# A change to a kernel

A Trainium2 kernel in raw Bass. Each change is traced through the code before it is run; then its result is given, and at the end why.

## The inputs

From the reference program:

~~~python
D_MODEL = 1024
BATCH = 1
SEQ = 512
DEPTH = 1
GRID_W = 64
HEAD_DIM_A = 128
N_Q_HEADS_A = 8
N_KV_HEADS_A = 2
ROPE_THETA = 10000.0
Q_BLOCK = 128
HEAD_DIM_B = 64
N_HEADS_PER_DIL = 4
DIL_PAIRS = ((128, 1), (512, 4), (2048, 16))
N_HEADS_B = N_HEADS_PER_DIL * len(DIL_PAIRS)
BAND_BLOCK = 64
N_REL_BUCKETS = 32
REL_MAX_DIST = 1024
D_FF = 4 * D_MODEL
D_PLE = 256
NORM_EPS = 1e-6
NEG_INF = -1e30
SPLIT_SIZES = (
    N_Q_HEADS_A * HEAD_DIM_A,
    N_KV_HEADS_A * HEAD_DIM_A,
    N_KV_HEADS_A * HEAD_DIM_A,
    N_HEADS_B * HEAD_DIM_B,
    N_HEADS_B * HEAD_DIM_B,
    N_HEADS_B * HEAD_DIM_B,
    D_MODEL,
    D_MODEL,
)
D_IN_PROJ = sum(SPLIT_SIZES)
MEM_LEN = 256
RET_HEADS = 4
RET_HEAD_DIM = 128
RET_WIDTH = RET_HEADS * RET_HEAD_DIM
DIFF_HEADS = 4
DIFF_HALF_DIM = 64
DIFF_V_DIM = 2 * DIFF_HALF_DIM
DIFF_WIDTH = DIFF_HEADS * DIFF_V_DIM
MIX_WIDTH = RET_WIDTH + DIFF_WIDTH
IN_COLS = 4 * RET_WIDTH + 3 * DIFF_WIDTH
MEM_HEADS = 4
D_FF_2 = 2816
EPS = 1e-6
def setup_inputs(seed=0):
    out = dict(first_inputs(seed))
    for name, value in second_inputs(seed + 1).items():
        if name != "x":
            out[name + "_2"] = value
    return out
def setup_inputs(seed=0):
    import zlib
    import numpy as np
    out = dict(_drawn_inputs(seed))
    spreads = {}
    factors = {'norm_mix_g': 6.079,
     'b_gate': 8.0,
     'q_norm_g': 8.0,
     'k_norm_g': 8.0,
     'norm_ple_g': 7.14,
     'norm_ffn1_2': 5.686,
     'ret_norm_2': 8.0,
     'diff_q_norm_2': 8.0,
     'diff_k_norm_2': 8.0,
     'diff_norm_2': 8.0,
     'norm_mem_q_2': 8.0,
     'norm_mem_kv_2': 8.0,
     'mem_q_norm_2': 8.0,
     'mem_k_norm_2': 8.0,
     'norm_ffn2_2': 8.0,
     'norm_out_2': 2.88}
    for name, (base, spread) in spreads.items():
        noise = np.random.default_rng([zlib.crc32(name.encode()), seed]).standard_normal(out[name].shape)
        drawn = base * np.exp(spread * noise) if base else spread * noise
        out[name] = __import__('jax').numpy.asarray(drawn.astype(out[name].dtype))
    for name, factor in factors.items():
        out[name] = (out[name] * factor).astype(out[name].dtype)
    return out
~~~

## The kernel

This version passes the check below. Parts that the changes do not touch are left out, as marked.

~~~python
import itertools
import math
import numpy as np
S = 512
DM = 1024
KT = DM // 128
MEM = 256
EPS = 1e-6
NEG = -1e30
LAM_INIT = 0.8 - 0.6
GAINS = ["norm_mix_g", "norm_mlp_g", "norm_ple_g", "final_norm_g", "norm_ffn1_2", "norm_mix_2",
         "norm_mem_q_2", "norm_mem_kv_2", "norm_ffn2_2", "norm_out_2"]
# ... lines 13 to 19 left out
NCOLS = _at
# ... lines 21 to 85 left out
    def mark(self, *events):
        self.count += self.by
        for event in events:
            EVENTS[event] = (self, self.count)
        return self.handle, self.by
# ... lines 91 to 93 left out
    def wait_ge(self, *events):
        for event in events:
            if event is None or self.dry:
                continue
            signal, value = EVENTS[alias.get(event, event)]
            if self.passed.get(signal, 0) < value:
                self.passed[signal] = value
                self.eng.wait_ge(signal.handle, value)
# ... lines 102 to 104 left out
    def then_inc(self, *args):
        return self
# ... lines 107 to 110 left out
        self.ap, self.after, self.free, self.slots, self.i = ap, after, ("free", name), None, 0
# ... lines 112 to 128 left out
    def take(self):
        i = self.free()[0][1]
        del self.idle[i]
        self.made[0] += 1
        use = Use((self.name, self.made[0]), self.slots[i], self.ends[i])
        use.i, use.slots, self.ends[i] = i, self, use.free
        return use
# ... lines 136 to 170 left out
PE, ACT, DVE, POOL = range(4)
# ... lines 172 to 179 left out
LENGTHS = {
# ... lines 181 to 186 left out
    "b_turn_lo": ((ACT, 1.2), (DVE, 1.4)), "b_pv": ((PE, 1.6),), "b_out": ((DVE, .7),), "b_done": ((ACT, .6), (DVE, .7)),
    "rope": ((DVE, .7), (ACT, 1.2)), "rope_turn": ((DVE, 2.1),), "rope_mean": ((PE, .4),), "rope_rms": ((ACT, .7), (DVE, .4)),
    "rope_add": ((DVE, .7),), "rope_out": ((ACT, .6), (DVE, .7)), "va": ((ACT, 1.6),), "va_lo": ((DVE, 1.8),),
    "a_s": ((PE, .7),), "a_max": ((DVE, .7), (ACT, .6)), "a_div": ((DVE, .15), (ACT, 1.22)), "a_div_v": ((DVE, 1.05),), "a_turn": ((PE, .44),), "a_split": ((ACT, .6), (DVE, .7)),
    "a_pv": ((PE, 2.7),), "a_out": ((ACT, .6), (DVE, .7)), "gz": ((DVE, .7),), "mix": ((ACT, 1.2), (DVE, 2.1)),
    "mix_lo": ((ACT, .6), (DVE, .7)), "add_x": ((DVE, .7),), "rows": ((ACT, .6),), "rows_lo": ((DVE, .75),),
    "relu": ((DVE, .7), (ACT, 1.2)), "act_lo": ((DVE, .7),), "silu": ((DVE, .7), (ACT, .6), (POOL, 1.4)), "swi": ((DVE, .7), (ACT, .6)),
    "p_rows": ((ACT, .6),), "ple": ((DVE, .7), (ACT, .6)), "ple_add": ((DVE, 1.4),), "two": ((DVE, 1.4), (ACT, 1.8), (DVE, 2.1)),
    "x_final": ((DVE, .75),), "df": ((DVE, .7), (ACT, .6)), "df_mean": ((PE, 1.27),), "df_rms": ((ACT, 1.8), (DVE, 1.4)),
    "df_out": ((DVE, .7),), "df_lo": ((ACT, .6), (DVE, .7)), "rf": ((DVE, .7),), "rf_lo": ((ACT, .6), (DVE, .7)), "rg": ((DVE, .7),),
    "dv": ((ACT, 1.6),), "dv_lo": ((DVE, 1.8),), "rv": ((DVE, 2.4), (ACT, 3.4)), "rv_lo": ((DVE, 1.4),), "silu_r": ((ACT, .6),),
    "hn": ((ACT, 1.2),), "hn_mean": ((PE, 1.27),), "hn_rms": ((ACT, 1.8), (DVE, 1.4)), "hn_out": ((DVE, 1.),), "hn_lo": ((ACT, .6), (DVE, .7)),
    "d_s": lambda j, i, *a: ((PE, .4 + .33 * i),), "d_map": lambda j, i, *a: ((DVE, .6 + .27 * i), (ACT, .6 + .2 * i)),
    "d_r": ((DVE, .4),), "d_scale": lambda j, i, *a: ((ACT, .3 + .1 * i),), "d_scale_v": lambda j, i, *a: ((DVE, .2 + .08 * i),), "d_sub": lambda j, i, *a: ((DVE, .27 + .14 * i),), "d_turn": lambda j, i, *a: ((PE, .11 + .11 * i),),
    "d_lo": lambda j, i, *a: ((ACT, .3 + .1 * i), (DVE, .3 + .13 * i)),
    "d_pv": ((PE, 1.8),), "r_s": lambda j, i, *a: ((PE, .68 - .17 * i),), "r_dec": lambda j, i, *a: ((DVE, .7 - .13 * i),),
    "r_lo": lambda j, i, *a: ((ACT, .6 - .1 * i), (DVE, .7 - .13 * i)), "r_pv": ((PE, 1.8),),
    "mem_rows": ((ACT, .4),), "mem_lo": ((DVE, .43),), "mk": ((DVE, .43), (ACT, .4)), "mk_mean": ((PE, 1.27),), "mk_rms": ((ACT, 1.2), (DVE, .9)),
    "mk_out": ((DVE, .9),), "mk_lo": ((ACT, .8), (DVE, .9)), "vm": ((ACT, .8),), "vm_lo": ((DVE, .9),), "mq": ((DVE, .7), (ACT, .6)),
# ... lines 206 to 212 stand in the diff
        self.hi, self.lo = (key, "h"), (key, "l")
class Panel:
    def __init__(self, i, off, spec, ops, use, n, first, blocks, low):
        self.i, self.off, self.spec, self.ops, self.use, self.n, self.first = i, off, spec, ops, use, n, first
        self.blocks, self.low, self.ncol = blocks, low, len(spec[3])
        self.width = spec[2] * self.ncol
        if i < 2:
            self.cuts = [slice(0, 256), slice(256, 512), slice(512, 1024)]
        elif low == "dma":
            self.cuts = [slice(0, self.width)]
        else:
            self.cuts = [slice(o, min(o + 512, self.width)) for o in range(0, self.width, 512)]
        self.done, self.landed = ("used", i), ("raw", i)
    def piece(self, k):
        return next(c for c, cut in enumerate(self.cuts) if k * self.ncol < cut.stop)
def build(nc, d):
# ... lines 229 to 236 left out
    O_W, O_G, O_U, O_T, O_R, O_S, O_K = 0, 32, 36, 40, 56, 60, 64
    O_X, O_A, O_B, O_C, O_D, O_E = 70, 86, 118, 150, 182, 214
# ... lines 239 to 241 left out
    ALL = Slots("bank", banks)
    FIL, JOB = (Slots("bank", banks, ids, ALL) for ids in (range(4), range(4, 8)))
    NW = 4
    wh_t = [at(f"wh{i}", [128, 1024], O_W + 8 * i, F32R) for i in range(NW)]
    wl_t = [at(f"wl{i}", [128, 1024], O_W + 8 * i + 4, F32R) for i in range(NW)]
    raw_t = [at(f"raw{i}", [128, 1024], O_W + 8 * i + 4) for i in range(NW)]
    T = Slots("tmp", [at(f"tmp{i}", [128, 512], o) for i, o in enumerate([O_T + 2 * i for i in range(6)] + [O_U, O_U + 2])])
    rsq_t = [at(f"rsq{i}", [128, 512], O_T + 12 + 2 * i) for i in range(2)]
# ... lines 250 to 254 left out
    cols_t = at("cols_sb", [128, NCOLS], O_K + 2.75)
# ... lines 256 to 258 left out
    mat_r = at("m1024r", [128, 128], O_K, F32R)[:, :]
# ... lines 260 to 276 left out
    HALF = slice(0, 256), slice(256, 512)
# ... lines 278 to 280 left out
    xs = x_t[:, :].rearrange("p (k n) -> p k n", k=KT)
    plan, panels, jobs = [], [], []
    clock = [0.0] * 4
    began = [0.0]
    orders = [[], [], []]
    taken = [[], [], []]
    def mark(*events):
        placed.update((event, began[0]) for event in events)
    def fit(engine, length):
        when = began[0]
        for start, end in taken[engine - 1]:
# ... lines 292 to 297 left out
    def put(name, *args):
        plan.append((name, args))
        lengths = LENGTHS.get(name, ())
        lengths = lengths(*args) if callable(lengths) else lengths
        first = {}
        for engine, length in lengths:
            if engine == PE:
                clock[PE] = began[0] = max(clock[PE], began[0]) + length
            else:
                when = fit(engine, length)
                first.setdefault(engine, when)
                began[0] = when + length
            began[0] += .1
        for engine in (ACT, DVE, POOL):
            orders[engine - 1].append((first.get(engine, began[0]), len(plan), name, args))
        mark((name,) + tuple(itertools.takewhile(lambda a: isinstance(a, int), args)))
        if args and isinstance(args[0], Panel):
            mark(("evicted", args[0].i))
        if args and isinstance(args[0], Norm):
            mark((name, args[0].key))
        if name in ("rows_lo", "act_lo", "hn_lo"):
            mark(*[("made", a.key) for a in args if isinstance(a, Tile)])
        for use in LAST_READ.get(name, lambda *args: ())(*args):
            use.slots.idle[use.i] = began[0]
    def spawn(job, after=0.0, rank=1):
# ... lines 323 to 339 left out
        began[0] = clock[PE]
# ... lines 341 to 349 left out
    def take(name, ks, n0, ops, use, n=512, ncol=128, first=True, blocks=None, low="vector"):
        ks = list(ks)
        cols = n0 if isinstance(n0, np.ndarray) else np.arange(n0, n0 + ncol)
        off = panels[-1].off + 128 * panels[-1].width if panels else 0
        panels.append(Panel(len(panels), off, (name, ks, len(ks), cols), ops, use, n, first, blocks, low))
        return panels[-1]
# ... lines 356 to 375 left out
    def side_by_side(specs, cut):
        ps = []
        for name, ks, n0, ops, ring, job in specs:
# ... lines 379 to 387 left out
    def panel(name, ks, n0, ops, ring, job=None, after=0, **kw):
# ... lines 389 to 403 left out
    class Norm:
# ... lines 405 to 408 left out
        def square(self, k, src, after, scale=None):
# ... lines 410 to 413 left out
        def add(self, k):
# ... lines 415 to 427 left out
    h1 = Tiles("h1", O_A, KT)
    n1 = Norm("n1", who="vector")
    QO, KO, VO, QB, KB_, VB, GA, GB = 0, 1024, 1280, 1536, 2304, 3072, 3840, 4864
# ... lines 431 to 441 left out
    OFFS = (0, NX0, NX0 + NX1)
# ... lines 443 to 472 left out
    def qk_local(pr, g, i):
        def job(p):
            yield [("rms", "n1"), (T, 1)]
            t = T.take()
            put("qkb", p, pr, g, i, t)
            yield
            put("qkb_lo", pr, g, i, t)
        return job
# ... lines 481 to 601 left out
    def mix(nb):
        def job(p):
            yield [("gz", 0, nb), ("gz", 1, nb)]
            put("mix", p, nb, zs[0, nb], zs[1, nb], ybs[nb])
            yield [mixed[nb].after]
            put("mix_lo", nb, zs[0, nb])
            mark(("made", mixed[nb].key))
# ... lines 609 to 624 stand in the diff
    put("load", 3)
    for k in range(KT):
        began[0] = 3 + 1.7 * k
        put("row1", k)
        if k in (0, 1, 3):
            for i in range(2):
                put("piece", i, (0, 1, None, 2)[k])
    for k in range(KT):
        clock[PE] = max(clock[PE], placed["row1", k]) + 1.36
        put("mm1", k)
        if k == 3:
            put("prep", 2, 0)
    put("prep", 2, 1)
    for i in (4,):
        put("load", i)
    put("prep", 3, 0)
    put("prep", 3, 1)
    for k in range(KT):
        began[0] = placed["row1", k]
# ... lines 644 to 693 left out
    for nb in range(6):
        gates(nb)
    for nb in range(KT):
# ... lines 697 to 704 left out
    def residual(scale, nb, then=None):
# ... lines 706 to 724 left out
    for nb in range(KT):
# ... lines 726 to 728 left out
        def __init__(self, tag, h, n_hidden, w2, scale, hidden, after, last=None):
# ... lines 730 to 816 left out
    for nb in range(KT):
# ... lines 818 to 827 left out
        n4b.bank = ALL.take()
# ... lines 829 to 833 left out
        for nb in range(KT):
# ... lines 835 to 867 left out
        after = F2
# ... lines 869 to 926 left out
    def tok_panel(name, n0, ops, job, blocks, low="vector"):
# ... lines 928 to 935 left out
    def head_norm(key, b, gain, dst, gate=None):
# ... lines 937 to 1015 left out
    def load_mem():
        yield [(MR, KT), (SA, 1)]
        mem_raw.extend(MR.take() for _ in range(KT))
        put("load_mem")
        began[0] = clock[PE] + 5
# ... lines 1021 to 1180 left out
    for nb in range(4):
# ... lines 1182 to 1187 left out
    for nb in range(4):
# ... lines 1189 to 1191 left out
    for nb in range(4):
# ... lines 1193 to 1196 left out
    for nb in range(4, KT):
# ... lines 1198 to 1200 left out
    last_bank, last_use, last_u, x_before = [], [], [], {}
    def last_sum(nb, now):
        yield [(T, 1), (SA, 0 if nb else 1)]
        nz.square(nb, x[nb], now)
        nz.add(nb)
        put("x_gain", nb)
    def last_halves(w2, ks, acts):
        idle((ALL, 8), (U, 1), (R, 1))
        ps = [take(w2, ks, 128 * nb, acts, [ALL.take(), ALL.take()]) for nb in range(KT - 3, KT)]
        sq = {}
        last_bank.extend(ALL.take() for _ in range(2))
        last_use.append(R.take())
        last_u.append(U.take())
        for nb in range(KT - 3, KT):
            x_before[nb] = x_now(nb)
        over = []
        def end(h):
# ... lines 1218 to 1228 stand in the diff
                idle((T, 1))
                put("mm_half", p.i, h)
                clock[PE] += 3 * p.spec[2] * .12
# ... lines 1232 to 1244 stand in the diff
    while jobs:
        beat()
        clock[PE] += .1
    landed, cast, added = ([Signal(f"{n}{i}", 16) for i in range(NW)] for n in ("landed", "cast", "added"))
    pieces = [[Signal(f"piece{i}_{c}", 16) for c in range(3)] for i in range(2)]
    loaded = {}
    def load_signal(name):
        if name not in loaded:
            loaded[name] = Signal("loaded_" + name, 16)
        return loaded[name]
    banked = Signal("banked")
    rounded, computed = Signal("rounded"), Signal("act_computed")
    rest_left, evicted = Signal("rest_left"), Signal("dve_computed")
    rest_left_g, summed = Signal("rest_left_g"), Signal("pool_computed")
    def source(p):
        return d["wts"][p.off:p.off + 128 * p.width].rearrange("(p n) -> p n", p=128)
    def tensor(e, gate):
# ... lines 1262 to 1273 left out
        def three(use, out, lh, ll, rh, rl, after_h=(), after_l=()):
# ... lines 1275 to 1324 left out
        def mean_mm(norm):
            use, n = norm.bank, norm.n
            gate.wait_ge((norm.key, "mean_h"), ("mat_r",))
            mm(use, use.ap[:, 0:n], mat_r, rsqr_t[0][:, 0:n])
            gate.wait_ge((norm.key, "mean_l"))
            mm(use, use.ap[:, 0:n], mat_r, rsqr_t[1][:, 0:n]).then_inc(*banked.mark((norm.key, "mean")))
        def table(bs):
            gate.wait_ge(("tables",))
            for n, gs in enumerate(((0,), (1, 2))):
                use = bs[n]
                for g in gs:
                    at_, cols = OFFS[g], NX1 if g else NX0
# ... lines 1337 to 1405 left out
        def rope_mean(key, s, use, j):
            gate.wait_ge((key, "sq"), ("mats",))
# ... lines 1408 to 1427 left out
        def feature_mean(key, s, use, m="m128"):
            gate.wait_ge((key, "sq"))
# ... lines 1430 to 1457 left out
        def ret_scores(j, i, use):
            q, k = feats["rq", j], feats["rk", j]
            n, qs_, ks = 512 - 128 * i, slice(128 * i, 512), slice(128 * i, 128 * i + 128)
# ... lines 1461 to 1463 left out
            mm(use, use.ap[:, 0:n], k.l[:, ks], q.h[:, qs_]).then_inc(*banked.mark(("r_s", j, i)))
# ... lines 1465 to 1494 left out
        def last_mean(h, t):
            use = last_bank[h]
            gate.wait_ge(("half_sum", h, 1))
            mm(use, use.ap[:, 0:256], mat_r.bitcast(F32), nz.sum.ap[:, HALF[h]])
            gate.wait_ge(("half_sq", KT - 1, h))
            mm(use, use.ap[:, 0:256], mat_r.bitcast(F32), t.ap[:, 0:256]).then_inc(*banked.mark(("last_mean", h), t.free))
        steps = {"warm": warm, "mm": panel_part, "mm1": first_two, "mm_half": token_half, "mean_mm": mean_mm, "table": table,
# ... lines 1502 to 1507 left out
        for name, args in plan:
            if name in steps:
                steps[name](*args)
    def scalar(e, gate):
# ... lines 1512 to 1517 left out
        def copy(out, in_, **kw):
            return e.activation(out, in_, FN.Copy, **kw)
        def square(out, in_, **kw):
            return e.activation(out, in_, FN.Square, **kw)
        def rsqrt(key, v, ln, y2):
            k = v.shape[0]
            tables(EXP)
            gate.wait_ge(("mats",))
            e.activation(ln, v, FN.Ln, bias=eps_c[0:k, :]).then_inc(*computed.mark((key, "ln")))
            gate.wait_ge((key, "ln"))
# ... lines 1528 to 1533 stand in the diff
            p = panels[i]
            gate.wait_ge(("raw", i, c))
            copy(wh_t[i][:, p.cuts[c]], raw_t[i][:, p.cuts[c]]).then_inc(*rounded.mark(("hi", i, c)))
        def prep(i, c):
            if i >= len(panels) or c >= len(panels[i].cuts):
                return
            p = panels[i]
            wh, wl = wh_t[i % NW][:, p.cuts[c]], wl_t[i % NW][:, p.cuts[c]]
# ... lines 1542 to 1544 left out
            else:
                gate.wait_ge(p.landed, ("used", i - NW) if i >= NW else None)
                copy(wh, raw_t[i % NW][:, p.cuts[c]]).then_inc(*rounded.mark(("hi", i, c)))
        def row1(k):
            gate.wait_ge(("x", k), ("cols",))
            copy(h1[k].h, x[k], scale=col("norm_mix_g", k)).then_inc(*computed.mark(h1[k].hi))
        def norm_square(norm, k, src, now, scale, t):
            gate.wait_ge(now, t.after)
            kw = {} if scale is None else {"scale": scale}
            square(t.ap[:, 0:norm.n], src, **kw).then_inc(*computed.mark((norm.key, "sq", k)))
        def round_mats():
            gate.wait_ge(("mats",))
            copy(mat_r, mat["m1024"]).then_inc(*computed.mark(("mat_r",)))
# ... lines 1558 to 1567 left out
        def local_v(pr, g, use, use2):
            gate.wait_ge(("vb_turn", pr, g), ("toe",))
            first = (0, 5, 9)[g]
# ... lines 1571 to 1609 left out
        def rope_in(p, key, gain, t, s, g):
            gate.wait_ge((key, "t"), g.after, s.after)
            copy(g.ap[:, :], t.ap[:, :], scale=col(gain)).then_inc(*computed.mark((key, "g")))
            square(s.ap[:, :], t.ap[:, :]).then_inc(*computed.mark((key, "sq")))
# ... lines 1614 to 1661 left out
        def relu(p, t, dst, norm):
            gate.wait_ge(("evicted", p.i))
            square(t.ap[:, :], t.ap[:, :]).then_inc(*computed.mark(("sqd", p.i)))
            gate.wait_ge(("sqd", p.i), dst.after)
            copy(dst.h, t.ap[:, :]).then_inc(*computed.mark(dst.hi))
        def silu(p, t, dst, norm):
            tables(SILU)
            gate.wait_ge(("evicted", p.i))
            e.activation(t.ap[:, :], t.ap[:, :], FN.Silu).then_inc(*computed.mark(("silu", p.i)))
# ... lines 1671 to 1715 left out
        def diff_in(p, key, t, s):
            gate.wait_ge(("evicted", p.i), s.after)
            square(s.ap[:, :], t.ap[:, :]).then_inc(*computed.mark((key, "sq")))
# ... lines 1719 to 1744 left out
        def head_norm_in(key, use, t, s):
            gate.wait_ge((key[0] + "_pv", key[1]), t.after, s.after)
            copy(t.ap[:, :], use.ap[:, :]).then_inc(*computed.mark((key, "t")))
            square(s.ap[:, :], use.ap[:, :]).then_inc(*computed.mark((key, "sq"), use.free))
# ... lines 1749 to 1751 left out
        def mem_key(p, j, i, t, s):
            gate.wait_ge(("evicted", p.i), s.after)
            square(s.ap[:, 0:MEM], t.ap[:, 0:MEM]).then_inc(*computed.mark(("mk_sq", j, i)))
# ... lines 1755 to 1767 left out
        def mem_query(p, j, i, t, s):
            gate.wait_ge(("evicted", p.i), s.after)
            square(s.ap[:, :], t.ap[:, :]).then_inc(*computed.mark(("mq_sq", j, i)))
# ... lines 1771 to 1797 left out
        def x_gain(nb):
            gate.wait_ge((nz.key, "sq", nb))
            copy(x[nb], x[nb], scale=col("norm_out_2", nb)).then_inc(*computed.mark(("xg", nb, 0), ("xg", nb, 1)))
        def half_x(p, nb, h, t):
            hs = x[nb][:, HALF[h]]
            gate.wait_ge(("half_x", nb, h), t.after)
            square(t.ap[:, 0:256], hs).then_inc(*computed.mark(("half_sq", nb, h)))
            if nb < KT - 1:
                gate.wait_ge(("half_sq", nb, h))
                copy(hs, hs, scale=col("norm_out_2", nb)).then_inc(*computed.mark(("xg", nb, h)))
        def last_r(h):
            use, hs = last_bank[h], HALF[h]
            out, ln, y2 = use.ap[:, 0:256], rsq_t[0][:, hs], rsq_t[1][:, hs]
            tables(EXP)
# ... lines 1812 to 1822 stand in the diff
                 "a_div": head_div, "a_split": head_split, "a_out": head_out, "mix": mix, "mix_lo": mix_lo, "rows": rows, "relu": relu,
                 "silu": silu, "swi": swi, "p_rows": p_rows, "ple": ple, "two": two, "lambda": lambdas, "dv": dv, "rv": rv,
                 "silu_r": silu_r, "df": diff_in, "df_rms": feature_rms, "hn_rms": feature_rms,
                 "df_lo": lambda t, dst: lo_part(t, dst, (dst.key, "y")), "hn_lo": lambda t, dst: lo_part(t, dst, (dst.key, "y")),
                 "rf_lo": lambda t, dst: lo_part(t, dst, (dst.key, "t")), "d_map": diff_map, "d_scale": diff_scale, "d_lo": diff_lo, "r_lo": ret_lo,
                 "hn": head_norm_in, "mem_rows": mem_rows, "mk": mem_key, "mk_rms": key_rms, "mk_lo": key_lo, "vm": v_mem,
                 "mq": mem_query, "mq_lo": query_lo, "mq_rms": query_rms, "m_max": mem_max, "m_div": mem_div, "m_lo": mem_lo, "m_out": mem_out,
                 "x_gain": x_gain, "half_x": half_x, "last_r": last_r}
        for _, _, name, args in sorted(orders[ACT - 1], key=lambda entry: entry[:2]):
            if name in steps:
                steps[name](*args)
    def vector(e, gate):
# ... lines 1835 to 1838 left out
        def newton(key, v, out, ln, y2, *ends):
            gate.wait_ge((key, "y2"))
            e.scalar_tensor_tensor(y2, v, EPS, y2, ALU.add, ALU.mult).then_inc(*evicted.mark((key, "d1")))
            gate.wait_ge((key, "d1"))
            return e.scalar_tensor_tensor(out, y2, 3.0, ln, ALU.subtract, ALU.mult, reverse0=True)
        def start():
            e.memset(T.slots[0][:, 0:256], 0.0).then_inc(*evicted.mark(("zeroed",)))
        def piece(i, c):
            p = panels[i]
            gate.wait_ge(("hi", i, c))
            sub(wl_t[i][:, p.cuts[c]], raw_t[i][:, p.cuts[c]], wh_t[i][:, p.cuts[c]]).then_inc(*rest_left.mark(("lo", i, c)))
        def prep(i, c):
            if i >= len(panels) or c >= len(panels[i].cuts) or panels[i].low != "vector":
                return
            cut = panels[i].cuts[c]
            gate.wait_ge(("hi", i, c))
            sub(wl_t[i % NW][:, cut], raw_t[i % NW][:, cut], wh_t[i % NW][:, cut]).then_inc(*rest_left.mark(("lo", i, c)))
        def row1(k):
            gate.wait_ge(h1[k].hi)
            e.scalar_tensor_tensor(h1[k].l, x[k], col("norm_mix_g", k), h1[k].h.bitcast(F32), ALU.mult, ALU.subtract).then_inc(*evicted.mark(h1[k].lo))
        def norm_add(norm, k):
# ... lines 1860 to 1862 left out
            gate.wait_ge((norm.key, "sq", k), norm.sum.after if k == 1 else (norm.key, "sum", k - 1))
            first = norm.ts[0].ap[:, 0:norm.n] if k == 1 else s
            tt(s, first, t, ALU.add).then_inc(*evicted.mark((norm.key, "sum", k), norm.ts[k].free, norm.ts[0].free if k == 1 else None))
# ... lines 1866 to 1879 left out
        def table(bs):
            gate.wait_ge(("tables",))
            for n, (lo, hi) in enumerate(((0, NX0), (NX0, NHOT))):
                gate.wait_ge(("table", n))
                tt(tab_t[:, lo:hi], bs[n].ap[0:4, 0:hi - lo], mask_t[:, lo:hi], ALU.add).then_inc(*evicted.mark(("biased",), bs[n].free))
# ... lines 1885 to 1904 left out
        def local_v_lo(pr, g, use, use2):
            first = (0, 5, 9)[g]
# ... lines 1907 to 1912 left out
        def local_scores(pr, n, bs):
            q = pairs[pr]
            g, blks = GROUPS[n]
            for e_ in range(2):
# ... lines 1917 to 1919 left out
                if not pr:
                    gate.wait_ge(h1[KT - 1].lo, ("n1", "sum", KT - 1))
                if blks == (1, 2):
                    s = use.ap[:, :].rearrange("p (b k) -> p b k", b=2)
                    tt(g0[:, 1:3, :], s, bias0.unsqueeze(1).to_broadcast([128, 2, 256]), ALU.add).then_inc(*evicted.mark(("bb", pr, n, e_), use.free))
                    gate.wait_ge(("bb", pr, n, e_))
                    e.tensor_reduce(q.nm[:, e_, 0, 1:3], g0[:, 1:3, :], X, ALU.max, negate=True).then_inc(*evicted.mark(("bmax", pr, n, e_, 0)))
                elif blks == (0, 3):
                    p0_, p3 = g0[:, 0, 64:256], g0[:, 3, 0:192]
                    tt(p0_, use.ap[:, 0:192], bias0[:, 64:256], ALU.add).then_inc(*evicted.mark(("bb0", pr, e_)))
                    tt(p3, use.ap[:, 256:448], bias0[:, 0:192], ALU.add).then_inc(*evicted.mark(("bb3", pr, e_), use.free))
# ... lines 1931 to 1934 left out
                else:
                    bt = bias_t[g][:, (2 * pr + e_) * 128:(2 * pr + e_) * 128 + 128]
                    s = use.ap[:, :].rearrange("p (c k) -> p c k", c=4)
                    tt(g12[g], s, bt.unsqueeze(1).to_broadcast([128, 4, 128]), ALU.add).then_inc(*evicted.mark(("bb", pr, n, e_), use.free))
# ... lines 1939 to 1946 left out
        def lse_max(pr, use):
# ... lines 1948 to 1954 left out
            e.tensor_reduce(w[:, 0, :, :].rearrange("p e c -> p c e"), q.z_t.rearrange("p (c e b) -> p c e b", c=4, e=2), X, ALU.add).then_inc(*evicted.mark(("bw0", pr)))
# ... lines 1956 to 1962 left out
            tt(q.den, w[:, 0, :, :], w[:, 1, :, :], ALU.add).then_inc(*evicted.mark(("bd1", pr)))
            gate.wait_ge(("bd1", pr))
            tt(q.den, q.den, w[:, 2, :, :], ALU.add).then_inc(*evicted.mark(("bd2", pr)))
# ... lines 1966 to 2001 left out
        def local_out(pr, e_, n, use, o):
            if n:
                dst = o.ap[64 * e_:64 * e_ + 64, :]
                gate.wait_ge(("b_pv", pr, e_, n), ("b_out", pr, e_, 0))
                tt(dst, dst, use.ap[0:64, :], ALU.add).then_inc(*evicted.mark(("b_out", pr, e_, 1), use.free))
# ... lines 2007 to 2012 left out
        def rope_turn(key, t, s, g, u):
# ... lines 2014 to 2016 left out
            gate.wait_ge((key, "sq"))
            tt(t.ap[:, :], g.ap[:, :], cos, ALU.mult).then_inc(*evicted.mark((key, "c"), g.free))
        def rope_add(key, t, u, s, j, dst):
            gate.wait_ge((key, "c"))
            tt(t.ap[:, :], t.ap[:, :], u.ap[:, :], ALU.add).then_inc(*evicted.mark((key, "cu"), (key, "y"), u.free))
# ... lines 2022 to 2024 left out
        def rope_rms(key, s, use, j, u):
            if j is None:
                newton(key, use.ap[:, :], s.ap[:, :], rsq_t[0][:, :], rsq_t[1][:, :]).then_inc(*evicted.mark((key, "rms"), use.free, u.free))
                return
            o, t1, t2 = scale_a[j]
            newton(key, use.ap[:, 0:4], o, t1, t2).then_inc(*evicted.mark((key, "rms"), use.free))
# ... lines 2031 to 2071 left out
        def mix(p, nb, za, zb, small):
# ... lines 2073 to 2077 left out
            tt(za.ap[:, :], za.ap[:, :], zb.ap[:, :], ALU.add).then_inc(*evicted.mark(("mix", nb), zb.free))
# ... lines 2079 to 2098 left out
        def silu(p, t, dst, norm):
# ... lines 2100 to 2104 left out
        def fgg_mul():
            o0, o1 = COLS["final_norm_g"][0], COLS["norm_ffn1_2"][0]
            tt(fgg, cols_t[:, o0:o0 + KT], cols_t[:, o1:o1 + KT], ALU.mult).then_inc(*evicted.mark(("fgg",)))
# ... lines 2108 to 2110 left out
        def ple_add(p, nb, small, t, was, now):
# ... lines 2112 to 2114 left out
            tt(x[nb], x[nb], t.ap[:, :], ALU.add).then_inc(*evicted.mark(now, t.free))
        def two(na, nb_, n, t):
# ... lines 2117 to 2121 left out
            newton(n.key, t.ap[:, :], n.r.ap[:, :], rsq_t[0][:, :], rsq_t[1][:, :]).then_inc(*evicted.mark(("two_n",), t.free, nb_.u.free))
            gate.wait_ge(("two_n",))
            tt(n.r.ap[:, :], n.r.ap[:, :], na.r.ap[:, :], ALU.mult).then_inc(*evicted.mark((n.key, "rms")))
        def x_final(nb, was, now, norm):
            gate.wait_ge(was, ("n4a", "sq", nb), ("n4b", "sq", nb), h4[nb].lo)
            e.scalar_tensor_tensor(x[nb], x[nb], col("final_norm_g", nb), norm.r.ap[:, :], ALU.mult, ALU.mult).then_inc(*evicted.mark(now, ("x_final", nb)))
        def tab_constants():
# ... lines 2129 to 2131 left out
            tt(mgain, cols_t[:, oq:oq + 2], cols_t[:, ok:ok + 2], ALU.mult).then_inc(*evicted.mark(("gains",)))
            o = COLS["lam"][0]
            tt(lprod, cols_t[:, o:o + 4:2], cols_t[:, o + 1:o + 4:2], ALU.mult).then_inc(*evicted.mark(("lprod",)))
        def lambdas(use):
            gate.wait_ge(("lexp",))
            e.scalar_tensor_tensor(nlam, lexp[:, 1:2], -LAM_INIT, lexp[:, 0:1], ALU.add, ALU.subtract).then_inc(*evicted.mark(("lam",)))
# ... lines 2138 to 2145 left out
        def rv(p, c, t0, t1):
            gate.wait_ge(p.done, ("rcol", "n5"))
            for i in range(4):
                q2, n2 = rv_sums[c, i]
                src = p.use[i // 2].ap[:, 256 * (i % 2):256 * (i % 2) + 256]
                e.tensor_reduce(q2, src.rearrange("p (h c) -> p h c", h=2), X, ALU.add).then_inc(*evicted.mark(("rv_q", c, i)))
# ... lines 2152 to 2173 left out
        def feature_rms(key, s, use, u):
            newton(key, use.ap[:, :], s.ap[:, :], rsq_t[0][:, :], rsq_t[1][:, :]).then_inc(*evicted.mark((key, "rms"), use.free, u.free))
# ... lines 2176 to 2192 left out
        def diff_sub(j, i, P):
# ... lines 2194 to 2196 left out
            e.scalar_tensor_tensor(a0, a0, rc[:, 0:1], a1, ALU.mult, ALU.add).then_inc(*evicted.mark(("d_sub", j, i), P[1].free))
# ... lines 2198 to 2226 left out
        def key_rms(j, s, use, u):
            newton(("mk", j), use.ap[:, 0:MEM], s[0].ap[:, 0:MEM], rsq_t[0][:, 0:MEM], rsq_t[1][:, 0:MEM]).then_inc(*evicted.mark((("mk", j), "rms"), use.free, u.free))
# ... lines 2229 to 2242 left out
        def query_sum(j, s0, s1):
            gate.wait_ge(("mq_sq", j, 0), ("mq_sq", j, 1))
            tt(s0.ap[:, :], s0.ap[:, :], s1.ap[:, :], ALU.add).then_inc(*evicted.mark(("mq_sum", j), s1.free))
        def query_rms(j, use):
            o, t1, t2 = scale_m[j]
            newton(("mq", j), use.ap[:, 0:4], o, t1, t2).then_inc(*evicted.mark(("mq_rms", j), use.free))
# ... lines 2249 to 2273 left out
        def mem_out_lo(j, bs):
            for i, use in enumerate(bs):
# ... lines 2276 to 2278 left out
        def half_x(p, nb, h, t):
            hs = x[nb][:, HALF[h]]
            gate.wait_ge(("done", p.i, HALF[h].start), x_before[nb])
            e.scalar_tensor_tensor(hs, p.use[h].ap[:, 0:256], 0.5, hs, ALU.mult, ALU.add).then_inc(*evicted.mark(("half_x", nb, h), p.use[h].free))
        def half_sum(p, nb, h, t):
            if nb < KT - 1:
                acc, n = nz.sum.ap[:, HALF[h]], nb - (KT - 3)
                gate.wait_ge(("half_sq", nb, h), ("half_sum", h, 0) if n else (nz.key, "sum", KT - 4))
                tt(acc, acc, t.ap[:, 0:256], ALU.add).then_inc(*evicted.mark(("half_sum", h, n), t.free))
            else:
                hs = x[nb][:, HALF[h]]
                gate.wait_ge(("half_sq", nb, h))
# ... lines 2291 to 2302 stand in the diff
        def spread(a, i):
            ap = a[:, :]
            return bass.AP(ap.tensor, a[:, 128 * i:128 * i + 1].offset, [list(ap.ap)[0], [384, i + 1], [1, 128]])
        steps = {"start": start, "piece": piece, "prep": prep, "prep_dma": prep, "row1": row1, "add": norm_add, "mean": mean, "rms": rms,
                 "rcol": rcolumns, "table": table, "qkb": local_qk, "qkb_lo": local_qk_lo, "vb": local_v, "vb_lo": local_v_lo,
# ... lines 2308 to 2311 left out
                 "rows_lo": rows_lo, "relu": relu, "act_lo": act_lo, "silu": silu, "swi": swi, "fgg": fgg_mul, "ple": ple,
# ... lines 2313 to 2321 left out
        for _, _, name, args in sorted(orders[DVE - 1], key=lambda entry: entry[:2]):
            if name in steps:
                steps[name](*args)
    def gpsimd(e, gate):
        def load_panel(i):
            if i < len(panels) and panels[i].low == "dma":
                p = panels[i]
                gate.wait_ge(("used", i - NW) if i >= NW else None)
                e.dma_start(wh_t[i % NW][:, 0:p.width], source(p)).then_inc(*cast[i % NW].mark(("hi", i, 0)))
        def prep(i, c):
            if i < len(panels) and panels[i].low == "dma" and c == 0:
                p = panels[i]
                gate.wait_ge(("minus", i))
                e.dma_start(wl_t[i % NW][:, 0:p.width], source(p), accum_op=ALU.add).then_inc(*added[i % NW].mark(("lo", i, 0)))
            if i >= len(panels) or c >= len(panels[i].cuts) or panels[i].low != "gpsimd":
                return
            cut = panels[i].cuts[c]
            gate.wait_ge(("hi", i, c))
            e.tensor_tensor(wl_t[i % NW][:, cut], raw_t[i % NW][:, cut], wh_t[i % NW][:, cut].bitcast(F32), ALU.subtract).then_inc(*rest_left_g.mark(("lo", i, c)))
        def norm_add(norm, k):
            if norm.who != "gpsimd" or k == 0:
                return
            s, t = norm.sum.ap[:, 0:norm.n], norm.ts[k].ap[:, 0:norm.n]
            gate.wait_ge((norm.key, "sq", k), norm.sum.after if k == 1 else (norm.key, "sum", k - 1))
            first = norm.ts[0].ap[:, 0:norm.n] if k == 1 else s
            e.tensor_tensor(s, first, t, ALU.add).then_inc(*summed.mark((norm.key, "sum", k), norm.ts[k].free, norm.ts[0].free if k == 1 else None))
        def silu(p, t, dst, norm):
# ... lines 2349 to 2367 stand in the diff
        def load_piece(i, c):
            cut = panels[i].cuts[c]
            e.dma_start(raw_t[i][:, cut], source(panels[i])[:, cut]).then_inc(*pieces[i][c].mark(("raw", i, c)))
        def load_panel(i):
            if i >= len(panels) or panels[i].low == "dma":
                return
            p = panels[i]
            gate.wait_ge(("used", i - NW) if i >= NW else None)
            e.dma_start(raw_t[i % NW][:, 0:p.width], source(p)).then_inc(*landed[i % NW].mark(p.landed))
        def load_mats():
            load("mats", mats_t[:, :], d["mats"], ("mats",))
        def load_table():
            load("tables", relb_t[:, :], d["relb"])
            load("tables", hot_t[:, :], d["hot"])
            load("tables", mask_t[:, :], d["mask"], ("tables",))
        def spread_table():
            gate.wait_ge(("biased",))
            load("row", tab_d, tab_t[:, :].unsqueeze(1).to_broadcast([4, COPIES, NHOT]), ("row",))
        def toeplitz():
            gate.wait_ge(("row",))
            for g, wd in enumerate((256, 128, 128)):
                for hd in range(4):
                    src = bass.AP(tab_d.tensor, tab_d.offset + hd * COPIES * NHOT + OFFS[g] + 127, [[NHOT - GO, COPIES], [-1, GO], [1, wd]])
                    load("toe", bias_t[g][:, hd * wd:hd * wd + wd], src, ("toe",))
            load("sel", sel_t[:, :], d["sel"], ("sel",))
            load("rope", rope_t[:, :], d["rope"], ("rope",))
        def reload_x():
            gate.wait_ge(panels[way_out[0]].done)
            for k in range(KT):
                load(f"x{k}", x[k], d["xT"][128 * k:128 * k + 128, :], ("x", k, 0))
        def load_p(k, t):
            gate.wait_ge(t.after)
            load(f"p{k}", t.ap[:, :], d["pT"][128 * k:128 * k + 128, :], ("p", k))
        def load_tab(i):
            gate.wait_ge(tabs[i].after)
            load(f"tab{i % 2}", tabs[i].ap[:, :], d["ali" if i < 4 else "dec"][i % 4], ("tab", i))
        def load_mem():
# ... lines 2405 to 2422 stand in the diff
        for signal in signals:
            signal.count, signal.handle = 0, ctx.enter_context(nc.semaphore("s_" + signal.name))
        block = ctx.enter_context(nc.Block())
        block.sync(lambda e: sync(e, Gate(e, False)))
        block.scalar(lambda e: scalar(e, Gate(e, False)))
# ... lines 2428 to 2430 left out
    return [p.spec for p in panels]
def kernel(**inputs):
# ... lines 2433 to 2437 left out
    arrays["xT"] = np.ascontiguousarray(a["x"][0].T)
# ... lines 2439 to 2441 left out
    cols = np.zeros((128, NCOLS), np.float32)
# ... lines 2443 to 2458 left out
    d["yT"] = nc.dram_tensor("d_yT", (DM, S), f32, kind="ExternalOutput").ap()
    order = build(nc, d)
    wts, at = np.empty(NWTS, np.float32), 0
    for name, ks, nk, c in order:
# ... lines 2463 to 2471 left out
~~~

## The check

Each version is built for the chip and then run in the instruction-level simulator with its race detector on. The run must end, and the outputs must be finite and agree with the reference within bounds. A version can fail by a data race, a semaphore race, a deadlock, NaN or inf, wrong values, a read of memory that it has not written, or a refusal by the build. The simulator fills memory that was never written with NaN and refuses most reads of bytes that still belong to an earlier tile.

## Change 1, to the kernel above

~~~diff
--- before.py
+++ after.py
@@ -206,7 +206,7 @@
     "mq_lo": ((ACT, .6), (DVE, .7)), "mq_sum": ((DVE, .7),), "mq_mean": ((PE, .3),), "mq_rms": ((ACT, .7), (DVE, .4)),
     "m_s": ((PE, .75),), "m_max": ((DVE, .45), (ACT, .41)), "m_div": ((DVE, .15), (ACT, 1.64)), "m_div_v": ((DVE, 1.25),), "m_turn": ((PE, .44),), "m_lo": ((ACT, .6), (DVE, .7)),
     "m_pv": ((PE, 1.4),), "m_out": ((ACT, .6),), "m_out_lo": ((DVE, 1.4),), "x_gain": ((ACT, .6),), "half_x": ((DVE, .45), (ACT, .8)),
-    "half_sum": ((DVE, .45),), "last_mean": ((PE, 1.27),), "last_r": ((ACT, 1.2), (DVE, .9), (ACT, .4)), "last_out": ((DVE, 2.3),)}
+    "half_sum": ((DVE, .45),), "last_mean": ((PE, 1.27),), "last_r": ((ACT, 1.2), (DVE, .9), (ACT, .4)), "last_out": lambda h, k0, k1: ((DVE, .37 * (k1 - k0)),), "last_out_g": ((POOL, 2.2),)}
 class Tile:
     def __init__(self, h, l, key, after=None):
         self.h, self.l, self.key, self.after = h, l, key, after
@@ -609,16 +609,20 @@
         return job
     def w_in_panel(n0, job, after=0, **kw):
         panel("w_in", range(KT), n0, h1, FIL, job, after, **kw)
+    first = [(QB, qk_local(0, 0, 0)), (KB_, qk_local(0, 0, 1))]
+    p0, p1 = (take("w_in", range(KT), n0, h1, JOB.take()) for n0, _ in first)
+    put("load_cols")
+    put("load_x_a", (1,))
+    for i in range(2):
+        put("load_piece_a", i, 1)
     put("start")
     warm = ALL.take()
     put("warm", warm, T.take())
-    first = [(QB, qk_local(0, 0, 0)), (KB_, qk_local(0, 0, 1))]
-    p0, p1 = (take("w_in", range(KT), n0, h1, JOB.take()) for n0, _ in first)
-    for c, ks in enumerate(((0,), (1,), (2, 3))):
-        put("load_x", ks)
+    put("load_x", (0,))
+    for c, ks in ((0, (2, 3)), (2, (4, 5, 6, 7))):
         put("load_piece", 0, c)
         put("load_piece", 1, c)
-    put("load_x", (4, 5, 6, 7))
+        put("load_x", ks)
     put("load", 2)
     put("load_mats")
     put("load_table")
@@ -1218,11 +1222,18 @@
             began[0] = max(clock[PE], over[h])
             put("last_mean", h, sq[KT - 1, h])
             if h:
-                put("last_out", 0)
-                began[0] -= 2.4
+                last_out(0, 3, 5)
+                began[0] -= 1.
             put("last_r", h)
+            put("last_out_g", h)
             if h:
-                put("last_out", h)
+                last_out(1, 0, 2)
+                last_out(1, 2, 4)
+                last_out(1, 4, 6)
+                put("store", 1, 6, 8)
+        def last_out(h, k0, k1):
+            put("last_out", h, k0, k1)
+            put("store", h, k0, k1)
         for h in range(2):
             for n, p in enumerate(ps):
                 nb = KT - 3 + n
@@ -1232,13 +1243,19 @@
                 if not h:
                     put("prep", p.i + 2, 0)
                     put("prep", p.i + 2, 1)
-                if h and not n:
-                    end(0)
                 sq[nb, h] = T.take()
                 began[0] = clock[PE]
                 put("half_x", p, nb, h, sq[nb, h])
-                put("half_sum", p, nb, h, sq[nb, h])
+                if (h, n) == (1, 1):
+                    last_out(0, 0, 3)
+                    put("store", 0, 5, 8)
+                else:
+                    if (h, n) == (1, 2):
+                        put("half_sum", ps[1], KT - 2, 1, sq[KT - 2, 1])
+                    put("half_sum", p, nb, h, sq[nb, h])
                 over[h:] = [began[0]]
+                if (h, n) == (1, 0):
+                    end(0)
                 beat()
         end(1)
     Ffn("f3", h7, 22, "ffn2_w2_2", 0.5, swiglu_hidden("ffn2_w1_2", "ffn2_w3_2", h7, n7), last_sum, last_halves)
@@ -1528,6 +1545,14 @@
             e.activation(ln, ln, FN.Exp, scale=-0.5, bias=lnh_c[0:k, :]).then_inc(*computed.mark((key, "exp")))
             gate.wait_ge((key, "exp"))
             square(y2, ln, scale=2.0).then_inc(*computed.mark((key, "y2")))
+        def load_cols():
+            e.dma_start(cols_t[:, :], d["cols"]).then_inc(*load_signal("cols").mark(("cols",)))
+        def load_x(ks):
+            for k in ks:
+                e.dma_start(x[k], d["xT"][128 * k:128 * k + 128, :]).then_inc(*load_signal(f"first_x{k}").mark(("x", k)))
+        def load_piece(i, c):
+            cut = panels[i].cuts[c]
+            e.dma_start(raw_t[i][:, cut], source(panels[i])[:, cut]).then_inc(*pieces[i][c].mark(("raw", i, c)))
         def start():
             tables(EXP)
         def piece(i, c):
@@ -1812,11 +1837,11 @@
             gate.wait_ge(("last_mean", h), last_u[0].after)
             rsqrt(("last", h), out, ln, y2)
             gate.wait_ge((("last", h), "rms"))
-            copy(use.ap[:, 256:512], last_use[0].ap[:, hs]).then_inc(*computed.mark(("last_r", h)))
+            copy(last_use[0].ap[:, hs], use.ap[:, 256:512]).then_inc(*computed.mark(("last_r", h)))
         def spread(a, i):
             ap = a[:, :]
             return bass.AP(ap.tensor, a[:, 128 * i:128 * i + 1].offset, [list(ap.ap)[0], [384, i + 1], [1, 128]])
-        steps = {"start": start, "piece": piece, "prep": prep, "prep_dma": prep, "row1": row1, "square": norm_square, "mat_r": round_mats,
+        steps = {"load_cols": load_cols, "load_x_a": load_x, "load_piece_a": load_piece, "start": start, "piece": piece, "prep": prep, "prep_dma": prep, "row1": row1, "square": norm_square, "mat_r": round_mats,
                  "mean": mean, "rms": rms, "qkb_lo": local_qk_lo, "vb_lo": local_v, "bs_exp": local_exp, "lse": lse,
                  "lse_max": lse_max, "b_turn_lo": local_turn_lo, "b_out": local_out, "b_done": local_done,
                  "rope": rope_in, "rope_rms": rope_rms, "rope_out": rope_out, "va": v_full, "a_max": head_max,
@@ -2291,12 +2316,12 @@
                 e.tensor_scalar(hs, hs, col("norm_out_2", nb), None, ALU.mult, ALU.bypass).then_inc(*evicted.mark(("xg", nb, h)))
         def last_r(h):
             use, hs = last_bank[h], HALF[h]
-            ins = newton(("last", h), use.ap[:, 0:256], last_use[0].ap[:, hs], rsq_t[0][:, hs], rsq_t[1][:, hs])
+            ins = newton(("last", h), use.ap[:, 0:256], use.ap[:, 256:512], rsq_t[0][:, hs], rsq_t[1][:, hs])
             ins.then_inc(*evicted.mark((("last", h), "rms")))
-        def last_out(h):
+        def last_out(h, k0, k1):
             r = last_bank[h].ap[:, 256:512]
-            gate.wait_ge(("last_r", h))
-            for k in range(5):
+            gate.wait_ge((("last", h), "rms"))
+            for k in range(k0, k1):
                 gate.wait_ge(("xg", k, h))
                 ins = tt(xs[:, k, HALF[h]], xs[:, k, HALF[h]], r, ALU.mult)
                 ins.then_inc(*evicted.mark(("y", k, h)))
@@ -2349,19 +2374,17 @@
             gate.wait_ge(("silu", p.i))
             e.tensor_tensor(t.ap[:, :], t.ap[:, :], norm.r.ap[:, :], ALU.mult).then_inc(*summed.mark(("silu_r", p.i)))
         def last_out(h):
-            gate.wait_ge((("last", h), "rms"))
-            for k in range(5, KT):
+            gate.wait_ge(("last_r", h))
+            for k in range(6 if h else 5, KT):
                 gate.wait_ge(("xg", k, h))
                 e.tensor_tensor(xs[:, k, HALF[h]], xs[:, k, HALF[h]], last_use[0].ap[:, HALF[h]], ALU.mult).then_inc(*summed.mark(("y", k, h)))
-        steps = {"load": load_panel, "load_dma": load_panel, "prep": prep, "prep_dma": prep, "add": norm_add, "silu": silu, "last_out": last_out}
+        steps = {"load": load_panel, "load_dma": load_panel, "prep": prep, "prep_dma": prep, "add": norm_add, "silu": silu, "last_out_g": last_out}
         for _, _, name, args in sorted(orders[POOL - 1], key=lambda entry: entry[:2]):
             if name in steps:
                 steps[name](*args)
     def sync(e, gate):
         def load(name, out, in_, *events):
             e.dma_start(out, in_).then_inc(*load_signal(name).mark(*events))
-        def start():
-            load("cols", cols_t[:, :], d["cols"], ("cols",))
         def load_x(ks):
             for k in ks:
                 load(f"x{k}", x[k], d["xT"][128 * k:128 * k + 128, :], ("x", k))
@@ -2405,18 +2428,17 @@
             for k, m in enumerate(mem_raw):
                 gate.wait_ge(m.after)
                 load(f"mem{k}", m.ap[:, :], d["memT"][128 * k:128 * k + 128, :], ("memx", k))
-        def last_out(h):
-            for k0, k1 in ((0, 2), (2, 5), (5, 8)):
-                gate.wait_ge(*[("y", k, h) for k in range(k0, k1)])
-                load(f"out{h}{k0}", d["yT"][128 * k0:128 * k1, HALF[h]].rearrange("(k p) n -> p k n", p=128), xs[:, k0:k1, HALF[h]], ("out", h, k0))
-        steps = {"start": start, "load_x": load_x, "load_piece": load_piece, "load": load_panel, "load_dma": load_panel, "load_mats": load_mats,
+        def store(h, k0, k1):
+            gate.wait_ge(*[("y", k, h) for k in range(k0, k1)])
+            load(f"out{h}{k0}", d["yT"][128 * k0:128 * k1, HALF[h]].rearrange("(k p) n -> p k n", p=128), xs[:, k0:k1, HALF[h]], ("out", h, k0))
+        steps = {"load_x": load_x, "load_piece": load_piece, "load": load_panel, "load_dma": load_panel, "load_mats": load_mats,
                  "load_table": load_table, "spread": spread_table, "toeplitz": toeplitz, "reload_x": reload_x, "load_p": load_p, "load_tab": load_tab,
-                 "load_mem": load_mem, "last_out": last_out}
+                 "load_mem": load_mem, "store": store}
         for name, args in plan:
             if name in steps:
                 steps[name](*args)
         for h in range(2):
-            gate.wait_ge(*[("out", h, k0) for k0 in (0, 2, 5)])
+            gate.wait_ge(*[("out", h, k0) for k0 in ((0, 2, 4, 6) if h else (0, 3, 5))])
     for program in (sync, scalar, vector, tensor, gpsimd):
         program(Dry(), Gate(None, True))
     with ExitStack() as ctx:
~~~

### Trace

1. Hunks in order.
- `LENGTHS`: `last_out` becomes a function of `(h, k0, k1)`, and `last_out_g` is a POOL entry.
- Opening: panels 0 and 1 take their JOB banks before `warm` takes from ALL. The `cols` load, x tile 1 and piece 1 of both panels move to new step names.
- `end`: `last_out` is split into ranges, `store` is new, and `last_out_g` is added.
- Half loop: `end(0)` moves after the sums of (1,0). The half sum of tile 6 for h=1 is deferred to (1,2).
- Scalar: three DMA steps are added. The `last_r` copy now goes from the PSUM bank to the R tile.
- Vector: Newton's result goes to `use.ap[:, 256:512]`. `last_out` waits on `rms` and takes k0..k1.
- GpSimd: `last_out` waits on `last_r` and starts at 6 for h=1.
- Sync: `start` is removed, `store` replaces `last_out`, and the final waits change.

2. Do all opening loads still exist exactly once? Tile 1 comes from `load_x_a`. Tile 0 comes from `put("load_x", (0,))`, and the loop gives (2,3) and (4,5,6,7). That is all eight. Piece 1 for i=0,1 comes from scalar, and pieces 0 and 2 from sync. All six `("raw", i, c)` events are marked, each on its own `pieces[i][c]`. `("cols",)` is now marked by scalar `load_cols`, replacing the removed sync `start`. Closed.

3. Can an event share a semaphore between two queues? Scalar uses `first_x{k}`, while sync keeps `x{k}` for the others and for `reload_x`. `loaded_x1` therefore reaches 16 at the reload instead of 32, and `mark` derives that count itself. The `cols` signal has one user. The Trainium skill's DMA page has SP and ACT as the HWDGE issuers, so plain copies from scalar are legal. Each of these waits needs the full 16 of a signal with one DMA in flight. Closed.

4. Does scalar wait on its own DMA before issuing it? `put` records plan time `began[0]`. The new names have no length in the printed `LENGTHS` lines, so they sort at time 0 with the smallest plan indices. They precede `start` and every `piece`. The `piece` wait on `("raw", i, 1)` follows the issue. The destinations `raw_t[i][:, 256:512]`, x[1] and `cols_t` are first-use memory in the printed lines. Closed.

5. Do the banks clash after reordering? `JOB` covers banks 4 to 7 over the pool `ALL`. Two JOB takes remove two of them from idle, and `warm` takes a remaining one. `take` deletes the slot from `self.idle`, so no bank is given twice. `Use` carries the previous end. Closed.

6. Run the half loop. h=0 handles n=0,1,2 and sets `over=[t0]`.
- (1,0): `mm_half`, `half_x(5,1)`, `half_sum(5,1)`, `over[1:]` set, then `end(0)`.
- (1,1): `mm_half`, `half_x(6,1)`, `last_out(0,0,3)`, store(0,0,3), store(0,5,8).
- (1,2): `mm_half`, `half_x(7,1)`, `half_sum(6,1)`, `half_sum(7,1)`.
- `end(1)` follows.

PE order stays `mm_half(1,0)`, `last_mean(0)`, `mm_half(1,1)`. `last_mean(1)` waits `("half_sum", 1, 1)`, which `half_sum(6,1)` marks with n=6-5=1. It also waits `("half_sq", 7, 1)`. Both come from work that does not depend on it. `sq[6,1]` is held longer. At h=1 the live squares are at most sq[7,0], sq[5,1], sq[6,1] and sq[7,1], against eight T slots, and `idle((T, 1))` guards each take. The body of `idle` is left out.

7. Could vector sort `last_out(0,0,3)` ahead of `last_r(0)` and wait on itself? With C0 the PE clock before `last_mean(0)`, scalar's `last_r` starts near C0+1.37 and vector's part near C0+2.67. `mm_half(1,1)` adds 3·spec[2]·.12. A panel fits 1024 columns of 128 each, so spec[2] is at most 8. With 6 (22 = 8+8+6) that is 2.16, which puts PE at C0+3.43. `half_x(6,1)` is placed next, then `last_out` near C0+5. Vector runs `last_r(0)` first. For `end(1)`, `last_out(0,3,5)` is placed near the start and its `rms` is long marked. `began[0] -= 1.` only brings `last_r(1)` level with it. The h=1 outputs are placed after the whole of `last_r(1)`. No self-wait.

8. Are all outputs produced and stored?

| h | vector k | GpSimd k | stores |
|---|---|---|---|
| 0 | 0..2, 3..4 | 5..7 | 0-3, 3-5, 5-8 |
| 1 | 0..1, 2..3, 4..5 | 6..7 | 0-2, 2-4, 4-6, 6-8 |

The final waits name (0,3,5) and (0,2,4,6), matching every `("out", h, k0)`. Seven distinct signals replace six, and with `first_x1` the growth is two semaphores. The total is not printed. Each multiply waits `("xg", k, h)`: tiles 0..4 from `x_gain`, 5 and 6 from scalar `half_x`, 7 from vector `half_sum`. Closed.

9. Does sync's new order block something? store(0,0,3), then store(0,5,8), then store(0,3,5) follow the plan. store(0,5,8) waits on GpSimd, which waits `("last_r", 0)` and `("xg", 7, 0)`. Both come before anything that awaits a store. These stores come after every printed panel use of h=0. No cycle appears.

10. Is Newton's new operand set legal? The last instruction reads `y2` and `ln`, both `rsq_t` in SBUF, and writes fp32 to PSUM. The earlier one reads `v` in PSUM and `y2` in SBUF. The multiply has x in SBUF and r in PSUM. The Trainium skill's PSUM page allows one PSUM tensor input on vector and 4-byte writes. GpSimd still reads `last_use[0]` in SBUF, never PSUM. Legal.

11. Who writes each copy of r before its reader? Vector writes bank columns 256:512, then marks `(("last", h), "rms")`, and vector's `last_out` waits that. Scalar waits it too, copies into `last_use[0].ap[:, hs]` and marks `("last_r", h)`, which GpSimd now awaits. The swap is consistent on both sides. The R tile's earlier vector readers finish before the `rms` count, so the new scalar write follows them. The other half of the R tile is disjoint.

12. Does the bank see two engines at once? After `rms` of h=1, scalar's copy reads bank `last_bank[1]`, columns 256:512. Vector's `last_out(1,0,2)` waits the same `rms` and reads the same columns. Nothing orders these two reads. For h=0 the vector read is placed later, after `half_x(6,1)`. The Trainium skill's PSUM page says that on the chip two different engines reading one bank and quadrant together collide, reads against reads included. Data-wise, no write is involved: the last writer is Newton, ordered before both, and no matmul touches the bank afterwards. A detector of unordered conflicting accesses has no write to pair. One that models read-read collisions would stop here. The check's wording does not settle which, so this stays the open risk.

13. Weighing. Loads, ordering, operands, stores and values all close. The riskiest new access is vector's read of `last_bank[1]` beside scalar's copy from it. For data it is closed by the wait on `(("last", h), "rms")`, but as a bank collision it is not closed. With two reads and no write, a clean run is the likelier forecast, and B is the alternative.

Verdict before the run: it passes the check (chance of passing: 66 in 100).

### Result

The version failed with a data race.

~~~text
PsumBankConflict: PSUM bank conflict (core 0): Activation READ(bank5) and the earlier DVE READ(bank5) both use PSUM bank 5, partitions 0-31, and nothing orders them: the earlier instruction is DVE instruction #1893 and engine Activation is only synchronized with DVE instructions through #1889.
Prior Instruction I-7775 : DVE TensorTensor out=[dt.float32@x_sb_81_set+1024:[[4096, 128], [1, 256]]] in=[dt.float32@x_sb_81_set+1024:[[4096, 128], [1, 256]], dt.float32@bank5_set+256:[[512, 128], [1, 256]]] op=AluOpType.mult  update:S[s_dve_computed]++1
Current Instruction I-3977 : ACT Activation wait:S[s_dve_computed]>=1210 out=[dt.float32@rstd1_74_set:[[512, 128], [1, 256]]] in=[dt.float32@bank5_set+256:[[512, 128], [1, 256]], 0, 1, 0] func=ActivationFunctionType.Copy  update:S[s_act_computed]++1
~~~

## Trying a fix

Step 12 found this unordered read pair but singled out h=1. The message shows h=0: x offset 1024 is tile 2, so DVE #1893 is `last_out(0, 0, 3)`, against scalar's `last_r(0)` copy, synchronized through #1889. Vector's wait must include `("last_r", h)`, covering both halves.

~~~diff
--- before.py
+++ after.py
@@ -2321,5 +2321,5 @@
         def last_out(h, k0, k1):
             r = last_bank[h].ap[:, 256:512]
-            gate.wait_ge((("last", h), "rms"))
+            gate.wait_ge((("last", h), "rms"), ("last_r", h))
             for k in range(k0, k1):
                 gate.wait_ge(("xg", k, h))
~~~

Scalar's copy, its last read of each bank, now completes before any vector multiply reads that bank. Scalar's `last_r` needs only Newton's result, and vector issues Newton before its multiplies, so no wait cycle appears. No memory or semaphore is added. The remaining risk is a fault in the later h=1 multiplies or stores that the first stop hid; the traced events and ranges there are complete, so a pass is likely. Chance of passing: 88 in 100.

The patched version passed the check.

The run confirms the wait from scalar's copy to vector's multiplies in the simulator; the patched version was not run on a chip. It cures the fault and keeps the rest of the change. Scalar's `last_r` needs more than Newton's result: it also waits on `("last_mean", h)` and `last_u[0].after`. No wait cycle appears because none of its waits needs a vector multiply of `last_out` for the same h, and the h=0 multiplies that stand ahead of Newton for h=1 wait for the earlier `last_r(0)`, not for `last_r(1)`. Vector gives up starting its multiplies straight after Newton. `("last_r", h)` alone would do, since scalar marks it only after waiting on `rms`.

## Why change 1 failed

Two engines' accesses to one PSUM bank and partition group, reads against reads included, must be ordered; the message applies this rule. Before the change Newton wrote the R tile in SBUF, scalar's copy filled the bank half, and vector's `last_out` waited on `("last_r", h)`, so copy and multiplies never met in the bank. The Trainium skill's PSUM page measures ScalarE-read with VectorE-read on one bank and quadrant as `PSUM_COLLISION`, with mostly wrong data where they overlap.

The trace in hindsight. Step 12 found the kind of fault: "Nothing orders these two reads." It then weighed it down for two reasons that do not hold.

First, it set h=0 aside because "the vector read is placed later". Placement in `orders` sorts each engine's own program and orders nothing between engines. A semaphore wait has to do that, and vector's wait there was on `rms`, which orders it only after Newton.

Second, it left read against read open, and step 13 took a clean run as the likelier forecast. "A detector of unordered conflicting accesses has no write to pair" was assumed without support, while the PSUM page that the step cites includes reads against reads.

Step 11 called the swap "consistent on both sides". That is true for the data, but it looked at who wrote r and not at which engines then share the bank. Step 7's "22 = 8+8+6" was a guess that did not affect the result.

To carry over. When a change lets two engines access the same quadrant of one PSUM bank, even if both only read, look for a semaphore wait, or a chain of them, that orders one access after the other; program placement and the absence of a write do not keep the bank safe.
